# A change to a kernel

A Trainium2 kernel in raw Bass. Each change is traced through the code before it is run; then its result is given, and at the end why.

## The inputs

From the reference program:

~~~python
D_MODEL = 1024
BATCH = 1
SEQ = 1024
DEPTH = 1
DEC_BATCH = 8
DEC_SEQ = 4
PAST_LEN = 8192
PAGE_SIZE = 128
SSM_D_INNER = 1536
SSM_HEAD_DIM = 64
SSM_HEADS = SSM_D_INNER // SSM_HEAD_DIM
SSM_GROUPS = 4
SSM_HEADS_PER_GROUP = SSM_HEADS // SSM_GROUPS
SSM_STATE = 128
SSM_CONV = 4
SSM_CHUNK = 128
SSM_CONV_DIM = SSM_D_INNER + 2 * SSM_GROUPS * SSM_STATE
GM_WIDTH = 512
GM_GROUPS = 4
GM_GROUP_DIM = GM_WIDTH // GM_GROUPS
GM_CHUNK = 128
IN_DIM = SSM_D_INNER + SSM_CONV_DIM + SSM_HEADS + 2 * GM_WIDTH
MEM_LEN = 256
MEM_HEADS = 4
MEM_HEAD_DIM = D_MODEL // MEM_HEADS
MOE_GROUPS = 4
MOE_EXPERTS_PER_GROUP = 4
MOE_EXPERTS = MOE_GROUPS * MOE_EXPERTS_PER_GROUP
MOE_TOP_K = 2
MOE_D_FF = 512
MOE_BLOCK = 128
NORM_EPS = 1e-6
kernel_name = 'hybrid_ssd_gmlp_hmoe_decode_step'
~~~

The reference program's inputs, by name, type and shape:

~~~text
x_prompt: float32 [1, 1024, 1024]
x_sample: float32 [8, 4, 1024]
mem_prompt: float32 [1, 256, 1024]
state_ssm: float32 [1, 8, 24, 64, 128]
state_conv: float32 [1, 8, 3, 2560]
cache_mem_k: float32 [1, 8, 256, 4, 256]
cache_mem_v: float32 [1, 8, 256, 4, 256]
norm_mix: float32 [1, 1024]
w_in: float32 [1, 1024, 5144]
conv_w: float32 [1, 4, 2560]
conv_b: float32 [1, 2560]
dt_bias: float32 [1, 24]
a_log: float32 [1, 24]
d_skip: float32 [1, 24]
ssm_norm: float32 [1, 1536]
w_a_proj: float32 [1, 1536, 1024]
gm_ln_g: float32 [1, 512]
gm_ln_b: float32 [1, 512]
gm_ws: float32 [1, 4, 128, 128]
gm_bs: float32 [1, 4, 128]
w_b_proj: float32 [1, 512, 1024]
w_gate: float32 [1, 1024, 2048]
b_gate: float32 [1, 2048]
w_out: float32 [1, 1024, 1024]
norm_mem: float32 [1, 1024]
norm_memkv: float32 [1, 1024]
w_mem_q: float32 [1, 1024, 1024]
w_mem_k: float32 [1, 1024, 1024]
w_mem_v: float32 [1, 1024, 1024]
w_mem_o: float32 [1, 1024, 1024]
norm_ffn: float32 [1, 1024]
w_router_group: float32 [1, 1024, 4]
b_router_group: float32 [1, 4]
w_router_expert: float32 [1, 1024, 16]
b_router_expert: float32 [1, 4, 4]
w_expert_gate: float32 [1, 16, 1024, 512]
w_expert_up: float32 [1, 16, 1024, 512]
w_expert_down: float32 [1, 16, 512, 1024]
norm_final: float32 [1024]
~~~

## The kernel

This version passes the check below. Parts that the changes do not touch are left out, as marked.

~~~python
from contextlib import ExitStack
import numpy as np
import concourse.bass as bass
import concourse.mybir as mybir
from concourse.alu_op_type import AluOpType as ALU
ACT = mybir.ActivationFunctionType
AX = mybir.AxisListType.X
F32 = mybir.dt.float32
I32 = mybir.dt.int32
U32 = mybir.dt.uint32
F32R = mybir.dt.float32r
P = 128
BANK = 512
D = 1024
SEQ = 1024
NB, LS = 8, 4
NS = NB * LS
T = SEQ + NS
NC = SEQ // P
NT = NC + 1
# ... lines 21 to 34 left out
NE = NG * EPG
FF = 512
FK = FF // P
EPS = 1e-6
# ... lines 39 to 47 left out
    def __init__(self, eng, sem, base=0):
        self.eng, self.sem, self.base, self.n = eng, sem, base, 0
# ... lines 50 to 60 left out
        self.ctx = ExitStack()
        self.names, self.sems, self.n_out = [], [], 0
    def sb(self, name, shape, dt=F32, ctx=None):
        if name in self.names:
            name = f"{name}_{len(self.names)}"
        self.names.append(name)
        return (ctx or self.ctx).enter_context(self.nc.sbuf_tensor(name, list(shape), dt))
# ... lines 68 to 70 left out
    def alias(self, name, shape, at):
        return self.nc.alloc_sbuf_tensor_at(name, list(shape), F32R, offset=at)
    def alias32(self, name, shape, at):
        return self.nc.alloc_sbuf_tensor_at(name, list(shape), F32, offset=at)
# ... lines 75 to 77 left out
    def sem(self, name):
        s = self.nc.alloc_semaphore(name)
        self.sems.append(s)
        return s
    def keep_busy(self, bank, n):
        for _ in range(n):
            self.nc.tensor.matmul(self.psum[:, bank, 0:P], self.ident[:], self.ident[:], start=True, stop=True)
# ... lines 85 to 97 left out
    ps = g.psum
# ... lines 99 to 128 left out
def stage_norm(g, tag, x, gain, dst, tiles, x_dram=None):
    nc, ps = g.nc, g.psum
# ... lines 131 to 135 left out
        ss = g.sb("n_ss", [P, tiles], ctx=ctx)
        ms = g.sb("n_ms", [P, tiles], ctx=ctx)
        rstd = g.sb("n_rstd", [P, tiles], ctx=ctx)
        s_x = g.sem(tag + "_x_loaded")
        s_zero = g.sem(tag + "_x_padded")
        s_sq = g.sem(tag + "_squares")
        s_ms = g.sem(tag + "_means")
# ... lines 143 to 198 left out
    nc.tensor.matmul(out, ah, w_h, start=start, stop=False)
    nc.tensor.matmul(out, ah, w_l, start=False, stop=False)
    return nc.tensor.matmul(out, al, w_h, start=False, stop=stop)
# ... lines 202 to 204 left out
        self.s_w = [g.sem(f"t_w_loaded{i}") for i in range(2)]
        self.w_in = g.d["w_in"][0].rearrange("(k p) n -> p k n", p=P)
    def load(self, sp, q, col):
        sp.dma_start(self.w[:, q], self.w_in[:, :, col]).then_inc(self.s_w[q], 16)
# ... lines 209 to 215 left out
        self.s_x = [g.sem(f"r_x_loaded{i}") for i in range(self.RING)]
# ... lines 217 to 230 left out
        for name, at in VEC.items():
# ... lines 232 to 237 left out
        for dst, name in ((g.dtb[:], "dt_bias"), (g.dskip[:], "d_skip"), (g.lng[:], "gm_ln_g"),
                          (g.lnb[:], "gm_ln_b"), (g.bs[:].rearrange("p g t -> p (g t)"), "gm_bs")):
# ... lines 240 to 242 left out
        src = d["x_prompt"][0][t * P:(t + 1) * P, :] if t < NC else d["x_sample"].rearrange("b t n -> (b t) n")
        sp.dma_start(self.x[0:src.shape[0], q, :], src).then_inc(self.s_x[q], 16)
    def load(self, sp):
        self.load_x(sp, 0)
        sp.dma_start(self.gain, self.g.flat["norm_mix"].partition_broadcast(P)).then_inc(self.s_gain, 16)
        for p in range(DK // 2):
            sp.dma_start(self.w[:, 0, 2 * p:2 * p + 2, :], self.w_in[:, 2 * p:2 * p + 2, COL_V:COL_V + BANK]
                         ).then_inc(self.s_w0[p], 16)
        for t in range(1, self.RING):
            self.load_x(sp, t)
def stage_rows(g, first):
    nc, ps = g.nc, g.psum
# ... lines 255 to 259 left out
    with ExitStack() as ctx:
        wh = g.sb("r_w_high", [P, DK, BANK], F32R, ctx=ctx)
        wl = g.sb("r_w_low", [P, DK, BANK], F32R, ctx=ctx)
# ... lines 263 to 266 left out
        junk = zs[:, 0:2, :].rearrange("p b n -> p (b n)")
# ... lines 268 to 275 left out
        ah, al = g.acs_parts
        s_at, s_ahr, s_alr, s_ast = (g.sem("r_acs_" + n) for n in ("turned", "high", "low", "stored"))
        s_sq, s_ms, s_xr, s_xn, s_tr, s_xz = (g.sem("r_x_" + n) for n in (
            "squared", "mean", "rstd", "normed", "turned", "padded"))
        s_w = [g.sem(f"r_w_loaded{i}") for i in range(2)]
# ... lines 281 to 295 left out
        s_hh, s_hl = g.sem("r_act_high"), g.sem("r_act_low")
        s_wh, s_wl, s_wf = g.sem("r_w_high_ready"), g.sem("r_w_low_ready"), g.sem("r_w_parts_used")
        s_dh, s_dl = g.sem("r_wdt_high_ready"), g.sem("r_wdt_low_ready")
        s_vt, s_stt, s_ve, s_aexp = g.sem("r_vec_turned"), g.sem("r_state_turned"), g.sem("r_vec_read"), g.sem("r_alog_exp")
        s_hr, s_vs = g.sem("r_sample_raw"), g.sem("r_sample_v_stored")
        PW, VB = 4, 5
# ... lines 302 to 475 left out
            def square(t):
                act.wait_ge(first.s_x[t % RING], 16 * (t // RING + 1))
                if t:
                    act.wait_ge(s_sq, t)
                nc.scalar.activation(junk, x[:, t % RING, :], ACT.Square, accum_out=xs[:, t:t + 1]).then_inc(s_sq, 1)
# ... lines 481 to 546 left out
            def normed(t):
                dve.wait_ge(s_xr, t + 1)
                nc.vector.scalar_tensor_tensor(x[:, t % RING, :], x[:, t % RING, :], xs[:, t:t + 1], gr,
                                               ALU.mult, ALU.mult).then_inc(s_xn, 1)
# ... lines 551 to 654 left out
    nc, ps = g.nc, g.psum
# ... lines 656 to 658 left out
        w, s_w = first.w, first.s_w
        wh = g.sb("t_w_high", [P, 2, DK, P], F32R, ctx=ctx)
        wl = g.sb("t_w_low", [P, 2, DK, P], F32R, ctx=ctx)
# ... lines 662 to 670 left out
        s_wh, s_wl = g.sem("t_w_high_ready"), g.sem("t_w_low_ready")
# ... lines 672 to 898 left out
def stage_ssd(g):
    nc, ps = g.nc, g.psum
    hh, hl = g.hT_high, g.hT_low
    w_gate = g.d["w_gate"][0].rearrange("(k p) n -> p k n", p=P)
    XW = R * HD
# ... lines 904 to 922 left out
        y = g.sb("s_y", [P, 2, XW], ctx=ctx)
# ... lines 924 to 926 left out
        junk = g.sb("s_junk", [P, XW], ctx=ctx)
        h = g.sb("s_h", [P, G, XW], ctx=ctx)
        ss = g.sb("s_ss", [P, G], ctx=ctx)
        rs = g.sb("s_rs", [P, G], ctx=ctx)
        wh = g.sb("s_w_high", [P, 2, DK, P], F32R, ctx=ctx)
        wl = g.sb("s_w_low", [P, 2, DK, P], F32R, ctx=ctx)
# ... lines 933 to 935 left out
        s_dl = [g.sem(f"s_sums_loaded{i}") for i in range(2)]
# ... lines 937 to 939 left out
        s_xr, s_e, s_ss, s_yn, s_ye = (g.sem("s_" + x) for x in (
            "x_rows", "exp", "squares", "y_normed", "yT_written"))
        s_mn, s_cbm, s_att, s_y1, s_y2, s_h = (g.sem("s_" + x) for x in (
            "differences_clamped", "cb_masked", "att", "y1", "y2", "h_updated"))
        s_xdd, s_hd, s_y3, s_yz, s_ms, s_rs = (g.sem("s_" + x) for x in (
            "xdd", "h_decayed", "y3", "yz", "mean", "rstd"))
        s_ht, s_ho = g.sem("s_h_turned"), g.sem("s_h_rows_ready")
        s_w = [g.sem(f"s_w_loaded{i}") for i in range(2)]
        s_wh, s_wl = g.sem("s_w_high_ready"), g.sem("s_w_low_ready")
# ... lines 949 to 970 left out
            def load(c, gg):
                x = g.x_scr[c].rearrange("p f t -> p f t")
                sp.dma_start(xin[:, gg, 0:3, :], x[:, 3 * gg:3 * gg + 3, :]).then_inc(s_in[gg], 16)
                sp.dma_start(xin[:, gg, 3:5, :], x[:, XF + gg:CF:G, :]).then_inc(s_in[gg], 16)
# ... lines 975 to 1264 left out
def stage_ssd_sample(g, merge):
    nc, ps, c = g.nc, g.psum, NC
    XW = R * HD
    gain = VEC["ssm_norm"]
    RING, OUTS, PT = 5, 3, 3
    h_in = g.d["state_ssm"][0].rearrange("b (h e) p n -> h (e p) b n", e=P // HD)
    h_out = g.out["ssm_s"].rearrange("b (f p) n -> f p b n", p=P)
    XR, BR, XG, CB, AC, TA, YO, YD = 0, 3, 4, 5, 6, 7, 4, 7
# ... lines 1273 to 1296 left out
        junk = g.sb("q_junk", [P, XW], ctx=ctx)
        ss = g.sb("q_ss", [P, 1], ctx=ctx)
# ... lines 1299 to 1312 left out
        s_y, s_sq, s_ms, s_rs, s_yn, s_yt = (g.sem("q_" + x) for x in (
            "y_chain", "squares", "mean", "rstd", "y_normed", "y_turned"))
# ... lines 1315 to 1317 left out
            def load(u):
                sp.dma_start(h0[:, u % RING], h_in[u]).then_inc(s_h0[u % RING], 16)
# ... lines 1320 to 1522 left out
class MergeIn:
    KT = XF + GMF
    KS = (slice(XF, KT), slice(0, XF))
    def __init__(self, g, at):
        self.g, self.at = g, at
        self.w = g.alias32("m_w", [P, self.KT, P], at)
        self.s_w = [g.sem(f"m_w_loaded{i}") for i in range(2)]
        self.s_yb = [g.sem(f"q_prompt_y_loaded{i}") for i in range(3)]
        self.s_ho = [g.sem(f"q_h_stored{i}") for i in range(3)]
        self.src = [g.d[n][0].rearrange("(k p) n -> p k n", p=P) for n in ("w_b_proj", "w_a_proj")]
    def load(self, sp, f, q):
        sp.dma_start(self.w[:, self.KS[q]], self.src[q][:, :, bass.ds(f * P, P)]).then_inc(self.s_w[q], 16)
def stage_merge(g, first, query_w):
    nc, ps, d = g.nc, g.psum, g.d
    yh, yl = g.y_parts
    uh, ul = g.u_parts
    KT, KS = first.KT, first.KS
# ... lines 1540 to 1542 left out
        wh = g.sb("m_w_high", [P, KT, P], F32R, ctx=ctx)
        wl = g.sb("m_w_low", [P, KT, P], F32R, ctx=ctx)
        gt = g.sb("m_gates", [P, 2, T], ctx=ctx)
        mo = g.sb("m_out", [P, 2, T], ctx=ctx)
        s_w, s_yb, s_ho = first.s_w, first.s_yb, first.s_ho
# ... lines 1548 to 1550 left out
        s_wh, s_wl = g.sem("m_w_high_ready"), g.sem("m_w_low_ready")
# ... lines 1552 to 1671 left out
def stage_out_query(g, x, x_dram, w, qT, qT_at, kv_at, mem):
    nc, ps, d = g.nc, g.psum, g.d
    wv = d["w_out"][0].rearrange("(k p) n -> p k n", p=P)
    wq = d["w_mem_q"][0].rearrange("(k p) n -> p k n", p=P)
    PW, AP_, MB, TB = 4, 3, 4, 6
    TPP = NT // AP_
    QC = P // NS
    with ExitStack() as ctx:
        wh = g.alias("v_w_high", [P, DK, BANK], qT_at + DK * BANK * 4)
        wl = g.alias("v_w_low", [P, DK, BANK], kv_at)
        act_T, al = g.R1T, g.R1_low
        ah = g.sb("v_act_high", [P, DK, T], F32R, ctx=ctx)
        xn = g.sb("v_xn", [P, 2, D], ctx=ctx)
        gr = g.sb("v_gain", [P, D], ctx=ctx)
        ss = g.sb("v_squares", [P, NT], ctx=ctx)
# ... lines 1687 to 1690 left out
        s_w = [[g.sem(f"v_w_loaded{j}_{p}") for p in range(PW)] for j in range(2)]
        s_x, s_gr = g.sem("v_x_loaded"), g.sem("v_gain_loaded")
# ... lines 1693 to 1695 left out
        s_z, s_az, s_mm, s_ad, s_ah, s_al, s_wh, s_wl, s_wf = (g.sem("v_" + n) for n in (
            "x_padded", "act_padded", "product", "added", "act_high", "act_low", "w_high", "w_low", "w_parts_used"))
        s_sq, s_ms, s_rs, s_xn, s_tr, s_hh, s_hl = (g.sem("v_" + n) for n in (
            "squared", "mean", "rstd", "normed", "turned", "h_high", "h_low"))
# ... lines 1700 to 1841 left out
            def square(c):
                act.wait_ge(s_ad, order(1, c) + 1)
                if c >= 2:
                    act.wait_ge(s_tr, c - 1)
                nc.scalar.activation(xn[:, c % 2, :], x[:, c, :], ACT.Square, accum_out=ss[:, c:c + 1]).then_inc(s_sq, 1)
            def h_high(c):
                act.wait_ge(s_tr, c + 1)
                nc.scalar.activation(ah[:, :, cols(c)], turned(c), ACT.Copy).then_inc(s_hh, 1)
# ... lines 1850 to 1904 left out
            def normed(c):
                dve.wait_ge(s_rs, c + 1)
                nc.vector.scalar_tensor_tensor(xn[:, c % 2, :], x[:, c, :], ss[:, c:c + 1], gr[:],
                                               ALU.mult, ALU.mult).then_inc(s_xn, 1)
# ... lines 1909 to 1954 left out
        self.rows = g.alias32("km_rows", [P, MT, D], rows_at)
# ... lines 1956 to 1958 left out
        self.s_gr, self.s_w = g.sem("k_gain_loaded"), g.sem("k_first_w_loaded")
        self.s_sq, self.s_ms, self.s_rs, self.s_xn = (g.sem("k_" + x) for x in ("squared", "mean", "rstd", "normed"))
    def load(self, sp):
        d = self.g.d
        for t in range(MT):
            sp.dma_start(self.rows[:, t, :], d["mem_prompt"][0][t * P:(t + 1) * P, :]).then_inc(self.s_mem[t], 16)
        sp.dma_start(self.gain, self.g.flat["norm_memkv"].partition_broadcast(P)).then_inc(self.s_gr, 16)
        wk = d["w_mem_k"][0].rearrange("(k p) n -> p k n", p=P)
        for p in range(self.EARLY):
            sp.dma_start(self.w[:, p], wk[:, 2 * p:2 * p + 2, 0:BANK]).then_inc(self.s_w, 16)
def stage_memory(g, kT, vr, first):
    nc, ps, d = g.nc, g.psum, g.d
    wkv = [d[n][0].rearrange("(k p) n -> p k n", p=P) for n in ("w_mem_k", "w_mem_v")]
    KT, PB, RING, PW = 0, 4, 4, 4
# ... lines 1973 to 2019 left out
            def product(n):
                j, t = n // MT, n % MT
                pe.wait_ge(s_ml, min(n + 1, MT))
                if n >= 4:
                    pe.wait_ge(s_ev, n - 3)
                for k in range(DK):
                    if t == 0 and k % 2 == 0:
                        pe.wait_ge(s_wl, PW * j + k // 2 + 1)
                    mm = matmul3(nc, ps[:, PB + n % 4, :], mh[:, k, t * P:(t + 1) * P], ml_[:, k, t * P:(t + 1) * P],
                                 wh[:, j % 2, k, :], wl[:, j % 2, k, :], k == 0, k == DK - 1)
                mm.then_inc(s_mm, 1)
# ... lines 2031 to 2094 left out
def stage_attention(g, qT, kT, vr, oT, mem_o):
# ... lines 2096 to 2100 left out
    with ExitStack() as ctx:
# ... lines 2102 to 2125 left out
            def load(ring, src, n, sem):
                sp.dma_start(ring[:, n % 2], src[n].rearrange("(t p) n -> p t n", p=P)).then_inc(sem[n % 2], 16)
# ... lines 2128 to 2235 left out
        def _(act):
            def exp(m):
                for i in range(2):
# ... lines 2239 to 2241 left out
                    nc.scalar.activation(pr[:, m % 2, i, :], ps[:, S + m % 2, i * ML:(i + 1) * ML], ACT.Exp,
                                         bias=nb[:, m % 2, i:i + 1], scale=SCALE,
                                         accum_out=sm[:, m % 2, i:i + 1]).then_inc(s_e, 1)
# ... lines 2245 to 2254 left out
            def sample_exp(n):
                act.wait_ge(t_nb, n + 1)
                nc.scalar.activation(prs[:], ps[:, SS, 0:ML], ACT.Exp, bias=st[:, 1:2], scale=SCALE,
                                     accum_out=st[:, 2:3]).then_inc(t_e, 1)
# ... lines 2259 to 2270 left out
        def _(dve):
# ... lines 2272 to 2277 left out
            def normed(m):
                q = m % 2
                dve.wait_ge(s_e, 2 * m + 2)
                nc.vector.reciprocal(ri[:, q, :], sm[:, q, :]).then_inc(s_ri, 1)
                dve.wait_ge(s_ri, m + 1)
                nc.vector.tensor_tensor(pr[:, q], pr[:, q], last(ri[:, q, :], ML), ALU.mult).then_inc(s_pn, 1)
# ... lines 2284 to 2332 left out
def stage_o_router(g, act_T, w, x, m):
    nc, ps, d = g.nc, g.psum, g.d
    NR = NG + NE
    PW, MB, TQ, LG, PR, CN, TB = 4, 4, 4, 6, 7, 0, 1
# ... lines 2337 to 2341 left out
    with ExitStack() as ctx:
        wh = g.sb("o_w_high", [P, DK, BANK], F32R, ctx=ctx)
        wl = g.sb("o_w_low", [P, DK, BANK], F32R, ctx=ctx)
        ah = g.sb("o_act_high", [P, DK, TP], F32R, ctx=ctx)
        al = g.R1_low
# ... lines 2347 to 2349 left out
        ss = g.sb("o_ss", [P, NT], ctx=ctx)
# ... lines 2351 to 2375 left out
        dst = g.sb("o_dest", [P, 2, NT], ctx=ctx)
# ... lines 2377 to 2392 left out
        s_gr, s_w, s_xst = g.sem("o_gain_loaded"), g.sem("o_w_loaded"), [g.sem(f"o_xg_stored{i}") for i in range(2)]
        s_res = [g.sem(f"o_residual_stored{i}") for i in range(NT)]
        s_mm, s_ad, s_ah, s_al, s_wh, s_wl, s_wf = (g.sem("o_" + n) for n in (
            "product", "added", "act_high", "act_low", "w_high", "w_low", "w_parts_used"))
        s_sq, s_ms, s_rstd, s_xg = g.sem("o_squares"), g.sem("o_means"), g.sem("o_rstd_ready"), g.sem("o_xg_ready")
        s_tr, s_ha, s_hd, s_lt = g.sem("o_turned"), g.sem("o_hT_even"), g.sem("o_hT_odd"), g.sem("o_tile_logits")
        s_c, s_c2, s_v, s_x, s_p, s_pr, s_tb, s_oh = (g.sem("o_" + n) for n in (
# ... lines 2400 to 2456 left out
        def _(pe):
# ... lines 2458 to 2465 left out
            def product(j, c):
# ... lines 2467 to 2540 left out
        def _(act):
# ... lines 2542 to 2549 left out
            def square(t):
                act.wait_ge(s_ad, NT + t + 1)
                if t >= 2:
                    act.wait_ge(s_tr, t - 1)
                    act.wait_ge(s_xst[t % 2], 16 * (t // 2))
                nc.scalar.activation(xg[:, t % 2, :], x[:, t, :], ACT.Square, accum_out=ss[:, t:t + 1]).then_inc(s_sq, 1)
# ... lines 2556 to 2578 left out
        def _(dve):
# ... lines 2580 to 2598 left out
            def normed(t):
                dve.wait_ge(s_rstd, t + 1)
                nc.vector.scalar_tensor_tensor(xg[:, t % 2, :], x[:, t, :], ss[:, t:t + 1], gr[:],
                                               ALU.mult, ALU.mult).then_inc(s_xg, 1)
# ... lines 2603 to 2728 left out
PC = DK * FF // 2
PIECES = 6
GU = 4
DW = PIECES - GU
def place_pieces(g):
# ... lines 2734 to 2736 left out
    g.pieces = g.big[:, 0:PIECES * PC].rearrange("p (q n) -> p q n", n=PC)
    g.s_piece = [g.sem(f"e_piece_loaded{i}") for i in range(PIECES)]
    def load_piece(sp, e, p):
        half, kt = p % 2, (DK, DK, FK)[p // 2] // 2
        src = weights[p // 2][e][:, half * kt:(half + 1) * kt, :]
        sp.dma_start(g.pieces[:, p, :].rearrange("p (k n) -> p k n", k=kt), src).then_inc(g.s_piece[p], 16)
    g.load_piece = load_piece
# ... lines 2744 to 2750 stand in the diff
        wl = g.sb("e_w_low", [P, PIECES, PC], F32R, ctx=ctx)
        tab = m.tab
        idx = g.sb("e_idx", [P, 1], U32, ctx=ctx)
        rows = g.sb("e_rows", [P, 1], U32, ctx=ctx)
        xb = g.sb("e_x", [P, D], ctx=ctx)
        xh = g.sb("e_xT_high", [P, DK, P], F32R, ctx=ctx)
        xl = g.sb("e_xT_low", [P, DK, P], F32R, ctx=ctx)
        sg = g.sb("e_silu", [P, FF], ctx=ctx)
        hh = g.sb("e_h", [P, FF], ctx=ctx)
        hth = g.sb("e_hT_high", [P, FK, P], F32R, ctx=ctx)
        htl = g.sb("e_hT_low", [P, FK, P], F32R, ctx=ctx)
        ob = g.sb("e_out", [P, D], ctx=ctx)
# ... lines 2763 to 2783 stand in the diff
        s_x = g.sem("e_x_gathered")
        s_wh, s_wl, s_dh, s_dl, s_xt, s_xh, s_xl, s_g, s_u, s_sg, s_h, s_ht, s_hh, s_hl, s_dn, s_oc, s_o, s_of = (
            g.sem("e_" + x) for x in (
                "w_high", "w_low", "down_high", "down_low", "x_turned", "x_high", "x_low", "gate", "up", "silu",
                "h", "h_turned", "h_high", "h_low", "down", "out_copied", "out_stored", "out_free"))
        block = ctx.enter_context(nc.Block("experts"))
        def rows_of(c):
            return P if c < NC else NS
        def start(eng, e):
            return eng.value_load(m.start[0:1, bass.ds(e, 1)], min_val=0, max_val=NBLK)
        def more(eng, e):
            return eng.value_load(m.more[0:1, bass.ds(e, 1)], min_val=0, max_val=NBLK)
# ... lines 2796 to 2813 stand in the diff
                for p in pieces:
                    if p < GU:
                        sp.wait_ge(s_wl, (e - 1) * GU + p + 1)
                    else:
                        sp.wait_ge(s_dl, (e - 1) * DW + p - GU + 1)
                    g.load_piece(sp, e, p)
            load(1, range(GU))
# ... lines 2821 to 2837 stand in the diff
                pool.wait_ge(s_xt, b + 1)
                pool.sem_inc(s_go, 1)
                nc.gpsimd.tensor_copy(idx[:], tab[:, bass.ds(b, 1)]).then_inc(s_ix, 1)
                pool.wait_ge(s_ix, b + 1)
                pool.sem_inc(s_go, 1)
                nc.gpsimd.indirect_dma_start(
                    out=xb[:], out_offset=None, in_=g.h_scr,
                    in_offset=bass.IndirectOffsetOnAxis(ap=idx[:, 0:1], axis=0)).then_inc(s_x, 16)
            def finish(b):
# ... lines 2847 to 2851 left out
                nc.gpsimd.indirect_dma_start(
                    out=g.res_scr, out_offset=bass.IndirectOffsetOnAxis(ap=rows[:, 0:1], axis=0),
                    in_=ob[:], in_offset=None, compute_op=ALU.add).then_inc(s_o, 16)
                pool.wait_ge(s_o, b * 16 + 16)
                pool.sem_inc(s_of, 1)
            for b in range(3):
# ... lines 2858 to 2915 stand in the diff
            pe.sem_inc(s_xt, 1)
            def turn(b):
                pe.wait_ge(s_x, b * 16 + 16)
                pe.wait_ge(s_xl, b)
                for k in range(DK):
# ... lines 2921 to 2933 stand in the diff
                return mm
            def hidden(e, b):
                pe.wait_ge(s_xl, b + 1)
                pe.wait_ge(s_sg, b)
                product(GA, xh, xl, 0, DK, FF, 0, lambda i: pe.wait_ge(s_wl, e * GU + 1 + i)).then_inc(s_g, 1)
                pe.wait_ge(s_h, b)
                product(UP, xh, xl, 2, DK, FF, 0, lambda i: pe.wait_ge(s_wl, e * GU + 3 + i)).then_inc(s_u, 1)
                turn(b + 1)
            def down(e, b):
                pe.wait_ge(s_hl, b + 1)
                pe.wait_ge(s_oc, b)
# ... lines 2945 to 2979 stand in the diff
                return nc.scalar.activation(dst, src, ACT.Copy)
            def turned(b):
                act.wait_ge(s_xt, b + 2)
                act.wait_ge(s_u, b)
                copy_(xh[:].rearrange("p k t -> p (k t)"), flat(ps[:, X:X + 2, :])).then_inc(s_xh, 1)
# ... lines 2985 to 2990 left out
            def silu(b):
                act.wait_ge(s_g, b + 1)
                act.wait_ge(s_h, b)
                nc.scalar.activation(sg[:], ps[:, GA, :], ACT.Silu).then_inc(s_sg, 1)
            def h_high(b):
                act.wait_ge(s_ht, b + 1)
                act.wait_ge(s_dn, b)
                copy_(hth[:].rearrange("p k t -> p (k t)"), ps[:, HT, :]).then_inc(s_hh, 1)
            def down_parts(e):
# ... lines 3000 to 3029 stand in the diff
                if not final:
                    high(e + 1, 0)
                    high(e + 1, 1)
                turned(b + 1)
# ... lines 3034 to 3048 stand in the diff
            high(0, 1)
# ... lines 3050 to 3056 stand in the diff
                dve.wait_ge(s_xh, b + 1)
                nc.vector.tensor_tensor(xl[:].rearrange("p k t -> p (k t)"), flat(ps[:, X:X + 2, :]),
                                        xh[:].bitcast(F32).rearrange("p k t -> p (k t)"), ALU.subtract).then_inc(s_xl, 1)
            def low(e, p):
                dve.wait_ge(s_wh, e * GU + p + 1)
                nc.vector.tensor_tensor(wl[:, p, :], raw[:, p, :], wh[:, p, :].bitcast(F32),
# ... lines 3063 to 3068 left out
            def h_low(b):
                dve.wait_ge(s_hh, b + 1)
                nc.vector.tensor_tensor(htl[:].rearrange("p k t -> p (k t)"), ps[:, HT, :],
                                        hth[:].bitcast(F32).rearrange("p k t -> p (k t)"), ALU.subtract).then_inc(s_hl, 1)
            def down_parts(e):
                for p in range(GU, PIECES):
# ... lines 3075 to 3086 stand in the diff
                    low(e + 1, 1)
                gated(b)
                turned(b + 1)
# ... lines 3090 to 3124 stand in the diff
        self.row = g.sb("row", [P, NBLK + 1], ctx=ctx)
        self.tw = g.sb("tw", [P, NBLK + 2], ctx=ctx)
        self.start = g.sb("start", [P, NE], I32, ctx=ctx)
        self.more = g.sb("more", [P, NE], I32, ctx=ctx)
def build(nc, d, out, stages=99):
    g = Prog(nc, d, out, stages)
    flat = {}
# ... lines 3132 to 3144 left out
    g.res_scr = nc.dram_tensor("res_scr", [T + P, D], F32, kind="Internal").ap()
# ... lines 3146 to 3275 left out
~~~

## The check

Each version is built for the chip and then run in the instruction-level simulator with its race detector on. The run must end, and the outputs must be finite and agree with the reference within bounds. A version can fail by a data race, a semaphore race, a deadlock, NaN or inf, wrong values, a read of memory that it has not written, or a refusal by the build. The simulator fills memory that was never written with NaN and refuses most reads of bytes that still belong to an earlier tile.

## Change 1, to the kernel above

~~~diff
--- before.py
+++ after.py
@@ -2744,7 +2744,7 @@
 FAR = 65536.0
 def stage_experts(g, m):
     nc, ps, d = g.nc, g.psum, g.d
-    X, GA, UP, HT, DN = 0, 2, 3, 4, 5
+    X, GA, UP, HT, DN, SPREAD = 0, 2, 3, 4, 5, 7
     with ExitStack() as ctx:
         raw, s_w = g.pieces, g.s_piece
         wh = g.sb("e_w_high", [P, PIECES, PC], F32R, ctx=ctx)
@@ -2763,21 +2763,36 @@
         far = g.sb("e_sample_rows", [P, NBLK + 1], ctx=ctx)
         row_s = g.sb("e_sample_row", [P, NBLK + 1], U32, ctx=ctx)
         free = [g.big[:, i * D:(i + 1) * D] for i in range(2 * NT)]
-        held = GU * PC // D
+        held = DW * PC // D
         kept = PIECES * PC // D
-        x = free[kept:] + free[0:NT - (2 * NT - kept)]
-        gf, rr, r1, ly = free[held - 4:held]
-        junk = g.sb("e_y_squares", [P, 2, D], ctx=ctx)
-        ss = g.sb("e_squares", [P, NT + 2], ctx=ctx)
-        rows0, idx_s, idx_s1 = (g.sb("e_" + n, [P, 1], U32, ctx=ctx) for n in ("rows_last", "idx_sample", "idx_sample_before"))
+        raw_l = g.big[:, 0:DW * PC].rearrange("p (q n) -> p q n", n=PC)
+        wl_l = g.alias("e_last_down_low", [P, DW, PC], g.big_at)
+        wh_l = g.alias("e_last_down_high", [P, DW, PC], g.big_at + kept * D * 4)
+        x = free[kept + held:] + free[held:kept]
+        x, gf = x[0:NT], x[NT]
+        order = [NC] + list(range(NC))
+        groups = (order[0:2], order[2:5], order[5:8], order[8:9])
+        rr, r1 = (g.sb("e_" + n, [P, D], ctx=ctx) for n in ("last_rows", "before_rows"))
+        ss = g.sb("e_squares", [P, NT + 3], ctx=ctx)
+        rows0, rows1, idx_s, idx_s1 = (g.sb("e_" + n, [P, 1], U32, ctx=ctx) for n in (
+            "rows_last", "rows_before", "idx_sample", "idx_sample_before"))
+        to_p, to_s = (g.sb("e_" + n, [P, 1], U32, ctx=ctx) for n in ("before_to_prompt", "before_to_sample"))
+        row_l, row_b, far_b, tw_l, tw_b, both = (g.sb("e_" + n, [P, 1], ctx=ctx) for n in (
+            "row_last", "row_before", "sample_row_before", "weight_last", "weight_before", "in_both"))
+        diag = g.sb("e_rows_diagonal", [P, P], ctx=ctx)
+        same = g.sb("e_same_row", [P, P], ctx=ctx)
         s_far, s_main, s_gf, s_rr = (g.sem("e_" + n) for n in ("sample_rows", "others_added", "gain_loaded", "last_rows_gathered"))
         s_l = [g.sem(f"e_x_loaded{i}") for i in range(NT)]
-        s_fo = g.sem("e_y_stored")
+        s_dw = [g.sem(f"e_last_down_loaded{i}") for i in range(DW)]
+        s_fs, s_fo = g.sem("e_y_sample_stored"), g.sem("e_y_stored")
         s_ss, s_ms, s_rs, s_y = (g.sem("e_y_" + n) for n in ("squares", "mean", "rstd", "ready"))
-        s_last, s_la, s_lx = (g.sem("e_last_" + n) for n in ("out", "added", "indices"))
-        s_r1 = g.sem("e_before_rows_gathered")
-        s_lss, s_lms, s_lrs, s_ly, s_lo = ([g.sem(f"e_{w}_{n}") for w in ("before", "last")] for n in (
-            "squares", "mean", "rstd", "ready", "stored"))
+        s_lx, s_dg, s_rt, s_sm, s_to = (g.sem("e_" + n) for n in (
+            "last_indices", "rows_diagonal", "rows_spread", "same_rows", "before_targets"))
+        s_d0, s_ob0, s_ov, s_rp, s_fin, s_fss = (g.sem("e_last_" + n) for n in (
+            "down_half", "before_half", "shared", "rows_ready", "sum", "sum_squares"))
+        s_r1, s_r1a, s_bss = g.sem("e_before_rows_gathered"), g.sem("e_before_added"), g.sem("e_before_squares")
+        s_lms, s_lrs, s_ly, s_lo = ([g.sem(f"e_{w}_{n}") for w in ("before", "last")] for n in (
+            "mean", "rstd", "ready", "stored"))
         s_ix = g.sem("e_idx_ready")
         s_rw = g.sem("e_rows_ready")
         s_go = g.sem("e_waited")
@@ -2796,18 +2811,23 @@
         def within(b):
             return nc.s_assert_within(b, 0, NBLK - 2, skip_runtime_bounds_check_because=(
                 "an expert's blocks are at most its slots over 128 and one more, NBLK - 1 in all"))
-        def each_block(eng, plain, last_of):
+        def each_block(eng, plain, last_of, at_last):
             def expert(e, final):
                 first, n = start(eng, e), more(eng, e)
                 with eng.If(n > 0):
                     with eng.Fori(0, n) as i:
-                        plain(e, i, within(first + i))
+                        plain(e, i, within(first + i), final)
                 last_of(e, n, within(first + n), final)
             with eng.Fori(0, NE - 1) as e:
                 expert(e, False)
+            at_last()
             expert(NE - 1, True)
         def flat(ap):
             return ap.rearrange("p b t -> p (b t)")
+        def spans(i):
+            cols = [c for c in groups[i] if c < NC]
+            return [(cols[0], cols[-1] + 1, P)] + [(NC, NT, NS)] * (NC in groups[i])
+        rstds = [sum(len(spans(q)) for q in range(i + 1)) for i, q in enumerate(groups) for _ in q]
         @block.sync
         def _(sp):
             def load(e, pieces):
@@ -2821,17 +2841,23 @@
             with sp.Fori(0, NE - 2) as e:
                 load(e + 2, range(GU))
                 load(e + 1, range(GU, PIECES))
-            load(NE - 1, range(GU, PIECES))
+            down_w = d["w_expert_down"][0].rearrange("e (k p) n -> e p k n", p=P)[NE - 1]
+            for i in range(DW):
+                sp.wait_ge(s_wl, (NE - 1) * GU + i + 1)
+                sp.dma_start(raw_l[:, i, :].rearrange("p (k n) -> p k n", n=D),
+                             down_w[:, i * (FK // 2):(i + 1) * (FK // 2), :]).then_inc(s_dw[i], 16)
             sp.wait_ge(s_wl, NE * GU)
+            sp.wait_ge(s_dl, (NE - 1) * DW)
             sp.dma_start(gf, g.flat["norm_final"].partition_broadcast(P)).then_inc(s_gf, 16)
             sp.wait_ge(s_main, 1)
-            for c in range(NT):
+            for c in order:
                 sp.dma_start(x[c][0:rows_of(c)], g.res_scr[c * P:c * P + rows_of(c), :]).then_inc(s_l[c], 16)
-            for c in range(NT):
-                sp.wait_ge(s_y, c + 1)
+            for i, c in enumerate(order):
+                sp.wait_ge(s_y, i + 1)
                 dst = g.out["y_p"][c * P:(c + 1) * P, :] if c < NC else g.out["y_s"]
-                sp.dma_start(dst, x[c][0:rows_of(c)]).then_inc(s_fo, 16)
-            sp.wait_ge(s_fo, 16 * NT)
+                sp.dma_start(dst, x[c][0:rows_of(c)]).then_inc(s_fo if c < NC else s_fs, 16)
+            sp.wait_ge(s_fs, 16)
+            sp.wait_ge(s_fo, 16 * NC)
         @block.gpsimd
         def _(pool):
             def gather(b):
@@ -2858,58 +2884,70 @@
                 gather(b)
             nb = within(start(pool, NE - 1) + more(pool, NE - 1))
             before = within(nb - 1)
+            pool.wait_ge(s_far, 3)
+            for dst, src, b in ((row_l, m.row, nb), (row_b, m.row, before), (far_b, far, before), (tw_l, m.tw, within(nb + 1)), (tw_b, m.tw, nb),
+                                (rows0, tab, nb), (rows1, tab, before), (idx_s, row_s, nb)):
+                nc.gpsimd.tensor_copy(dst[:], src[:, bass.ds(b, 1)]).then_inc(s_lx, 1)
+            pool.wait_ge(s_lx, 8)
+            nc.gpsimd.tensor_scalar(diag[:], g.ident[:], row_l[:, 0:1], None, ALU.mult).then_inc(s_dg, 1)
             with pool.Fori(0, before) as b:
                 gather(b + 3)
                 finish(b)
             pool.sem_inc(s_main, 1)
-            gather(nb + 2)
+            nc.gpsimd.indirect_dma_start(
+                out=rr[:], out_offset=None, in_=g.res_scr,
+                in_offset=bass.IndirectOffsetOnAxis(ap=rows0[:, 0:1], axis=0)).then_inc(s_rr, 16)
+            nc.gpsimd.indirect_dma_start(
+                out=r1[:], out_offset=None, in_=g.res_scr,
+                in_offset=bass.IndirectOffsetOnAxis(ap=rows1[:, 0:1], axis=0)).then_inc(s_r1, 16)
+            def factors(i):
+                for c, (lo, hi, n) in enumerate(spans(i)):
+                    s = ss[0:n, lo:hi]
+                    pool.wait_ge(s_ss, sum(len(q) for q in groups[0:i + 1]))
+                    nc.gpsimd.tensor_scalar(s, s, 1.0 / D, EPS, ALU.mult, ALU.add).then_inc(s_ms, 1)
+                for c, (lo, hi, n) in enumerate(spans(i)):
+                    s = ss[0:n, lo:hi]
+                    pool.wait_ge(s_ms, sum(len(spans(q)) for q in range(i + 1)))
+                    nc.gpsimd.tensor_tensor(s, s, g.mhalf[0:n, 0:hi - lo], ALU.pow).then_inc(s_rs, 1)
+            def factor(i):
+                s = ss[:, NT + i:NT + i + 1]
+                nc.gpsimd.tensor_scalar(s, s, 1.0 / D, EPS, ALU.mult, ALU.add).then_inc(s_lms[i], 1)
+                pool.wait_ge(s_lms[i], 1 + i)
+                nc.gpsimd.tensor_tensor(s, s, g.mhalf[:, 0:1], ALU.pow).then_inc(s_lrs[i], 1)
+            def to_prompt(i, row, src):
+                nc.gpsimd.indirect_dma_start(
+                    out=g.out["y_p"], out_offset=bass.IndirectOffsetOnAxis(ap=row[:, 0:1], axis=0),
+                    in_=src[:], in_offset=None, bounds_check=SEQ - 1, oob_is_err=False).then_inc(s_lo[i], 16)
+            def to_sample(i, row, src):
+                nc.gpsimd.indirect_dma_start(
+                    out=g.out["y_s"], out_offset=bass.IndirectOffsetOnAxis(ap=row[:, 0:1], axis=0),
+                    in_=src[:], in_offset=None, bounds_check=NS - 1, oob_is_err=False).then_inc(s_lo[i], 16)
+            factors(0)
+            pool.wait_ge(s_r1, 16)
             pool.wait_ge(s_oc, nb)
             pool.sem_inc(s_go, 1)
-            nc.gpsimd.tensor_copy(rows[:], tab[:, bass.ds(before, 1)]).then_inc(s_lx, 1)
-            nc.gpsimd.tensor_copy(rows0[:], tab[:, bass.ds(nb, 1)]).then_inc(s_lx, 1)
-            pool.wait_ge(s_far, 3)
-            nc.gpsimd.tensor_copy(idx_s1[:], row_s[:, bass.ds(before, 1)]).then_inc(s_lx, 1)
-            nc.gpsimd.tensor_copy(idx_s[:], row_s[:, bass.ds(nb, 1)]).then_inc(s_lx, 1)
-            pool.wait_ge(s_lx, 4)
-            for c in range(NT):
-                pool.wait_ge(s_l[c], 16)
-            nc.gpsimd.indirect_dma_start(
-                out=g.res_scr, out_offset=bass.IndirectOffsetOnAxis(ap=rows[:, 0:1], axis=0),
-                in_=ob[:], in_offset=None, compute_op=ALU.add).then_inc(s_o, 16)
-            def scaled(c, n, squares, mean, rstd, at):
-                pool.wait_ge(squares, at + 1)
-                nc.gpsimd.tensor_scalar(ss[0:n, c:c + 1], ss[0:n, c:c + 1], 1.0 / D, EPS, ALU.mult, ALU.add).then_inc(mean, 1)
-                pool.wait_ge(mean, at + 1)
-                nc.gpsimd.tensor_tensor(ss[0:n, c:c + 1], ss[0:n, c:c + 1], g.mhalf[0:n, 0:1], ALU.pow).then_inc(rstd, 1)
-            def written(i, row, row_in_sample, src):
-                pool.wait_ge(s_ly[i], 1)
-                nc.gpsimd.indirect_dma_start(
-                    out=g.out["y_p"], out_offset=bass.IndirectOffsetOnAxis(ap=row[:, 0:1], axis=0),
-                    in_=src, in_offset=None, bounds_check=SEQ - 1, oob_is_err=False).then_inc(s_lo[i], 16)
-                nc.gpsimd.indirect_dma_start(
-                    out=g.out["y_s"], out_offset=bass.IndirectOffsetOnAxis(ap=row_in_sample[:, 0:1], axis=0),
-                    in_=src, in_offset=None, bounds_check=NS - 1, oob_is_err=False).then_inc(s_lo[i], 16)
-                pool.wait_ge(s_lo[i], 32)
-            pool.wait_ge(s_ss, NT)
-            nc.gpsimd.tensor_scalar(ss[:, 0:NC], ss[:, 0:NC], 1.0 / D, EPS, ALU.mult, ALU.add).then_inc(s_ms, 1)
-            nc.gpsimd.tensor_scalar(ss[0:NS, NC:NT], ss[0:NS, NC:NT], 1.0 / D, EPS, ALU.mult, ALU.add).then_inc(s_ms, 1)
-            pool.wait_ge(s_ms, 2)
-            nc.gpsimd.tensor_tensor(ss[:, 0:NC], ss[:, 0:NC], g.mhalf[:, 0:NC], ALU.pow).then_inc(s_rs, 1)
-            nc.gpsimd.tensor_tensor(ss[0:NS, NC:NT], ss[0:NS, NC:NT], g.mhalf[0:NS, 0:1], ALU.pow).then_inc(s_rs, 1)
-            pool.wait_ge(s_o, nb * 16)
-            pool.sem_inc(s_of, 1)
-            nc.gpsimd.indirect_dma_start(
-                out=r1, out_offset=None, in_=g.res_scr,
-                in_offset=bass.IndirectOffsetOnAxis(ap=rows[:, 0:1], axis=0)).then_inc(s_r1, 16)
-            nc.gpsimd.indirect_dma_start(
-                out=rr, out_offset=None, in_=g.res_scr,
-                in_offset=bass.IndirectOffsetOnAxis(ap=rows0[:, 0:1], axis=0)).then_inc(s_rr, 16)
-            for i in range(2):
-                scaled(NT + i, P, s_lss[i], s_lms[i], s_lrs[i], 0)
-            pool.wait_ge(s_fo, 16 * NT)
-            written(0, rows, idx_s1, r1)
-            written(1, rows0, idx_s, ly)
-            pool.wait_ge(s_x, nb * 16 + 48)
+            nc.gpsimd.tensor_tensor(r1[:], r1[:], ob[:], ALU.add).then_inc(s_r1a, 1)
+            factors(1)
+            pool.wait_ge(s_bss, 1)
+            factor(0)
+            factors(2)
+            factors(3)
+            pool.wait_ge(s_fss, 2)
+            nc.gpsimd.tensor_tensor(ss[:, NT + 1:NT + 2], ss[:, NT + 1:NT + 2], ss[:, NT + 2:NT + 3], ALU.add).then_inc(s_lms[1], 1)
+            pool.wait_ge(s_lms[1], 1)
+            factor(1)
+            pool.wait_ge(s_to, 2)
+            pool.wait_ge(s_fs, 16)
+            pool.wait_ge(s_ly[0], 1)
+            to_sample(0, to_s, r1)
+            pool.wait_ge(s_ly[1], 1)
+            to_sample(1, idx_s, rr)
+            pool.wait_ge(s_fo, 16 * NC)
+            to_prompt(0, to_p, r1)
+            to_prompt(1, rows0, rr)
+            pool.wait_ge(s_lo[0], 32)
+            pool.wait_ge(s_lo[1], 32)
+            pool.wait_ge(s_x, nb * 16 + 32)
             pool.sem_inc(s_go, 1)
         @block.tensor
         def _(pe):
@@ -2921,13 +2959,13 @@
                     tr = nc.tensor.transpose(ps[:, X + k // 4, (k % 4) * P:(k % 4 + 1) * P],
                                              xb[:, k * P:(k + 1) * P], g.ident[:])
                 tr.then_inc(s_xt, 1)
-            def product(bank, ah, al, p, kt, n, col, split):
+            def product(bank, ah, al, p, kt, n, col, split, w=(wh, wl)):
                 for k in range(kt):
                     half = k // (kt // 2)
                     if k % (kt // 2) == 0:
                         split(half)
                     q, at = p + half, (k % (kt // 2)) * n + col
-                    w_h, w_l = wh[:, q, at:at + BANK], wl[:, q, at:at + BANK]
+                    w_h, w_l = (t[:, q, at:at + BANK] for t in w)
                     nc.tensor.matmul(ps[:, bank, :], ah[:, k, :], w_h, start=(k == 0), stop=False)
                     nc.tensor.matmul(ps[:, bank, :], ah[:, k, :], w_l, start=False, stop=False)
                     mm = nc.tensor.matmul(ps[:, bank, :], al[:, k, :], w_h, start=False, stop=(k == kt - 1))
@@ -2945,35 +2983,67 @@
                 for j in range(2):
                     mm = product(DN + j, hth, htl, 4, FK, D, j * BANK,
                                  lambda i: pe.wait_ge(s_dl, e * DW + 1 + i))
+                    if j == 0:
+                        mm.then_inc(s_d0, 1)
                 mm.then_inc(s_dn, 1)
+            def last_down_half(j):
+                mm = product(DN + j, hth, htl, 0, FK, D, j * BANK,
+                             lambda i: pe.wait_ge(s_dl, (NE - 1) * DW + 1 + i), (wh_l, wl_l))
+                mm.then_inc(s_d0 if j == 0 else s_dn, 1)
+            def last_down(b):
+                pe.wait_ge(s_hl, b + 1)
+                pe.wait_ge(s_oc, b)
+                for j in range(2):
+                    last_down_half(j)
+            def shared(b, j):
+                if j == 0:
+                    pe.wait_ge(s_xl, b + 2)
+                    pe.wait_ge(s_ob0, 1)
+                else:
+                    pe.wait_ge(s_oc, b)
+                nc.tensor.matmul(ps[:, X + j, :], same[:], ob[:, j * BANK:(j + 1) * BANK], start=True, stop=True).then_inc(s_ov, 1)
             def turn_h(b):
                 pe.wait_ge(s_h, b + 1)
                 pe.wait_ge(s_hl, b)
                 for k in range(FK):
                     tr = nc.tensor.transpose(ps[:, HT, k * P:(k + 1) * P], hh[:, k * P:(k + 1) * P], g.ident[:])
                 tr.then_inc(s_ht, 1)
-            def others(e, first):
+            def others(e, first, down_of):
                 n = more(pe, e)
                 with pe.If(n > 0):
                     with pe.Fori(0, n) as i:
                         b = within(first + i)
                         hidden(e, b + 1)
-                        down(e, b)
+                        down_of(b)
                         turn_h(b + 1)
             g.keep_busy(UP, 23)
             turn(0)
             g.keep_busy(UP, 6)
             hidden(0, 0)
+            pe.wait_ge(s_dg, 1)
+            nc.tensor.matmul(ps[:, SPREAD, 0:P], g.ones[:], diag[:], start=True, stop=True).then_inc(s_rt, 1)
             turn_h(0)
-            others(0, 0)
-            with pe.Fori(0, NE - 1) as e:
+            others(0, 0, lambda b: down(0, b))
+            with pe.Fori(0, NE - 2) as e:
                 b = within(start(pe, e) + more(pe, e))
                 hidden(e + 1, b + 1)
                 down(e, b)
                 turn_h(b + 1)
-                others(e + 1, b + 1)
-            g.keep_busy(UP, 28)
-            down(NE - 1, within(start(pe, NE - 1) + more(pe, NE - 1)))
+                others(e + 1, b + 1, lambda b: down(e + 1, b))
+            b = within(start(pe, NE - 2) + more(pe, NE - 2))
+            hidden(NE - 1, b + 1)
+            down(NE - 2, b)
+            turn_h(b + 1)
+            others(NE - 1, b + 1, last_down)
+            nb = within(start(pe, NE - 1) + more(pe, NE - 1))
+            pe.wait_ge(s_sm, 1)
+            shared(nb, 0)
+            g.keep_busy(SPREAD, 6)
+            pe.wait_ge(s_hl, nb + 1)
+            pe.wait_ge(s_oc, nb)
+            last_down_half(0)
+            shared(nb, 1)
+            last_down_half(1)
         @block.scalar
         def _(act):
             def copy_(dst, src):
@@ -3000,30 +3070,47 @@
                 act.wait_ge(s_dn, start(act, e))
                 high_down(e, 4)
                 high_down(e, 5)
-            def out(n, done):
+            def out(n):
                 act.wait_ge(s_dn, n)
                 act.wait_ge(s_of, n)
                 nc.scalar.activation(ob[:], flat(ps[:, DN:DN + 2, :]), ACT.Copy,
-                                     scale=m.tw[:, bass.ds(n, 1)]).then_inc(done, 1)
-            def square(c):
+                                     scale=m.tw[:, bass.ds(n, 1)]).then_inc(s_oc, 1)
+            def out_half(n, j, halves, done):
+                act.wait_ge(halves, n)
+                act.wait_ge(s_of, n)
+                act.wait_ge(s_lx, 8)
+                nc.scalar.activation(ob[:, j * BANK:(j + 1) * BANK], ps[:, DN + j, :], ACT.Copy,
+                                     scale=tw_b[:, 0:1]).then_inc(done, 1)
+            junk = (flat(ps[:, GA:GA + 2, :]), xb[:])
+            def square(i, b):
+                c = order[i]
                 n = rows_of(c)
                 act.wait_ge(s_l[c], 16)
-                if c >= 2:
-                    act.wait_ge(s_ss, c - 1)
-                nc.scalar.activation(junk[0:n, c % 2, :], x[c][0:n], ACT.Square, accum_out=ss[0:n, c:c + 1]).then_inc(s_ss, 1)
+                if i == 0:
+                    act.wait_ge(s_h, b + 1)
+                if i >= 2:
+                    act.wait_ge(s_ss, i - 1)
+                nc.scalar.activation(junk[i % 2][0:n], x[c][0:n], ACT.Square, accum_out=ss[0:n, c:c + 1]).then_inc(s_ss, 1)
             def last_squares():
-                act.wait_ge(s_r1, 16)
+                act.wait_ge(s_r1a, 1)
                 act.wait_ge(s_ss, NT)
-                nc.scalar.activation(junk[:, 0, :], r1, ACT.Square, accum_out=ss[:, NT:NT + 1]).then_inc(s_lss[0], 1)
-                act.wait_ge(s_la, 1)
-                nc.scalar.activation(junk[:, 1, :], ob[:], ACT.Square, accum_out=ss[:, NT + 1:NT + 2]).then_inc(s_lss[1], 1)
-            def plain(e, i, b):
+                nc.scalar.activation(junk[1], r1[:], ACT.Square, accum_out=ss[:, NT:NT + 1]).then_inc(s_bss, 1)
+                for j in range(2):
+                    act.wait_ge(s_fin, j + 1)
+                    nc.scalar.activation(junk[0][:, j * BANK:(j + 1) * BANK], rr[:, j * BANK:(j + 1) * BANK], ACT.Square,
+                                         accum_out=ss[:, NT + 1 + j:NT + 2 + j]).then_inc(s_fss, 1)
+            def last_high():
+                for i in range(DW):
+                    act.wait_ge(s_dw[i], 16)
+                    copy_(wh_l[:, i, :], raw_l[:, i, :]).then_inc(s_dh, 1)
+            def plain(e, i, b, final):
                 silu(b)
                 turned(b + 1)
                 with act.If(b > 0):
-                    out(b, s_oc)
-                with act.If(i < 1):
-                    down_parts(e)
+                    out(b)
+                if not final:
+                    with act.If(i < 1):
+                        down_parts(e)
                 h_high(b)
             def last_of(e, n, b, final):
                 silu(b)
@@ -3034,15 +3121,20 @@
                 if not final:
                     high(e + 1, 2)
                     high(e + 1, 3)
-                with act.If(b > 0):
-                    out(b, s_oc)
-                with act.If(n < 1):
-                    down_parts(e)
-                h_high(b)
-                if final:
-                    for c in range(NT):
-                        square(c)
-                    out(b + 1, s_last)
+                if not final:
+                    with act.If(b > 0):
+                        out(b)
+                    with act.If(n < 1):
+                        down_parts(e)
+                    h_high(b)
+                else:
+                    for i in range(2):
+                        square(i, b)
+                    out_half(b, 0, s_d0, s_ob0)
+                    out_half(b, 1, s_dn, s_oc)
+                    h_high(b)
+                    for i in range(2, NT):
+                        square(i, b)
                     last_squares()
             act.sem_inc(s_of, 1)
             high(0, 0)
@@ -3050,7 +3142,7 @@
             turned(0)
             high(0, 2)
             high(0, 3)
-            each_block(act, plain, last_of)
+            each_block(act, plain, last_of, last_high)
         @block.vector
         def _(dve):
             def turned(b):
@@ -3075,12 +3167,18 @@
                     dve.wait_ge(s_dh, e * DW + p - GU + 1)
                     nc.vector.tensor_tensor(wl[:, p, :], raw[:, p, :], wh[:, p, :].bitcast(F32),
                                             ALU.subtract).then_inc(s_dl, 1)
-            def plain(e, i, b):
+            def plain(e, i, b, final):
                 gated(b)
                 turned(b + 1)
-                with dve.If(i < 1):
-                    down_parts(e)
+                if not final:
+                    with dve.If(i < 1):
+                        down_parts(e)
                 h_low(b)
+            def last_low():
+                for i in range(DW):
+                    dve.wait_ge(s_dh, (NE - 1) * DW + i + 1)
+                    nc.vector.tensor_tensor(wl_l[:, i, :], raw_l[:, i, :], wh_l[:, i, :].bitcast(F32),
+                                            ALU.subtract).then_inc(s_dl, 1)
             def last_of(e, n, b, final):
                 if not final:
                     low(e + 1, 0)
@@ -3090,35 +3188,68 @@
                 if not final:
                     low(e + 1, 2)
                     low(e + 1, 3)
-                with dve.If(n < 1):
-                    down_parts(e)
+                if not final:
+                    with dve.If(n < 1):
+                        down_parts(e)
                 h_low(b)
+            def same_rows():
+                dve.wait_ge(s_rt, 1)
+                nc.vector.tensor_scalar(same[:], ps[:, SPREAD, 0:P], row_b[:, 0:1], None, ALU.is_equal).then_inc(s_sm, 1)
+                dve.wait_ge(s_sm, 1)
+                nc.vector.tensor_reduce(both[:], same[:], AX, ALU.add).then_inc(s_sm, 1)
+                dve.wait_ge(s_sm, 2)
+                nc.vector.scalar_tensor_tensor(to_p[:], both[:], FAR, row_b[:], ALU.mult, ALU.add).then_inc(s_to, 1)
+                nc.vector.scalar_tensor_tensor(to_s[:], both[:], FAR, far_b[:], ALU.mult, ALU.add).then_inc(s_to, 1)
+            def at_last():
+                last_low()
+                same_rows()
             nc.vector.tensor_scalar(far[:], m.row[:], float(SEQ), FAR, ALU.is_lt, ALU.mult).then_inc(s_far, 1)
             dve.wait_ge(s_far, 1)
-            nc.vector.tensor_tensor(far[:], far[:], m.row[:], ALU.add).then_inc(s_far, 1)
+            nc.vector.scalar_tensor_tensor(far[:], m.row[:], -float(SEQ), far[:], ALU.add, ALU.add).then_inc(s_far, 1)
             dve.wait_ge(s_far, 2)
-            nc.vector.tensor_scalar(row_s[:], far[:], -float(SEQ), None, ALU.add).then_inc(s_far, 1)
+            nc.vector.tensor_copy(row_s[:], far[:]).then_inc(s_far, 1)
             low(0, 0)
             low(0, 1)
             turned(0)
             low(0, 2)
             low(0, 3)
-            each_block(dve, plain, last_of)
-            def normed(c):
+            each_block(dve, plain, last_of, at_last)
+            def normed(i):
+                c = order[i]
                 n = rows_of(c)
-                dve.wait_ge(s_rs, 1 if c < NC else 2)
+                dve.wait_ge(s_rs, rstds[i])
                 nc.vector.scalar_tensor_tensor(x[c][0:n], x[c][0:n], ss[0:n, c:c + 1], gf[0:n],
                                                ALU.mult, ALU.mult).then_inc(s_y, 1)
+            def rows_ready(j):
+                h = slice(j * BANK, (j + 1) * BANK)
+                if j == 0:
+                    dve.wait_ge(s_rr, 16)
+                dve.wait_ge(s_ov, j + 1)
+                nc.vector.tensor_tensor(rr[:, h], rr[:, h], ps[:, X + j, :], ALU.add).then_inc(s_rp, 1)
+            def summed(j, n):
+                h = slice(j * BANK, (j + 1) * BANK)
+                if j == 0:
+                    dve.wait_ge(s_d0, n)
+                else:
+                    dve.wait_ge(s_dn, n)
+                dve.wait_ge(s_rp, j + 1)
+                nc.vector.scalar_tensor_tensor(rr[:, h], ps[:, DN + j, :], tw_l[:, 0:1], rr[:, h],
+                                               ALU.mult, ALU.add).then_inc(s_fin, 1)
+            blocks = start(dve, NE - 1) + more(dve, NE - 1) + 1
             dve.wait_ge(s_gf, 16)
-            for c in range(NT):
-                normed(c)
-            dve.wait_ge(s_last, 1)
-            dve.wait_ge(s_rr, 16)
-            nc.vector.tensor_tensor(ob[:], ob[:], rr, ALU.add).then_inc(s_la, 1)
-            dve.wait_ge(s_lrs[0], 1)
-            nc.vector.scalar_tensor_tensor(r1, r1, ss[:, NT:NT + 1], gf, ALU.mult, ALU.mult).then_inc(s_ly[0], 1)
-            dve.wait_ge(s_lrs[1], 1)
-            nc.vector.scalar_tensor_tensor(ly, ob[:], ss[:, NT + 1:NT + 2], gf, ALU.mult, ALU.mult).then_inc(s_ly[1], 1)
+            for i in range(2):
+                normed(i)
+            rows_ready(0)
+            normed(2)
+            rows_ready(1)
+            summed(0, blocks)
+            normed(3)
+            summed(1, blocks)
+            for i in range(4, NT):
+                normed(i)
+            for i, t in enumerate((r1, rr)):
+                dve.wait_ge(s_lrs[i], 1)
+                nc.vector.scalar_tensor_tensor(t[:], t[:], ss[:, NT + i:NT + i + 1], gf, ALU.mult, ALU.mult).then_inc(s_ly[i], 1)
 class Tables:
     def __init__(self, g, ctx):
         self.tab = g.sb("tab", [P, NBLK + 1], U32, ctx=ctx)
~~~

### Trace

1. The hunks in order.
- Constants: `SPREAD` = PSUM bank 7.
- Layout: `held`, `raw_l`, `wl_l`, `wh_l`, `x`, `gf`, `order`, `groups`; `rr` and `r1` become own tiles; new [P,1] tiles, `diag`, `same`; new semaphores.
- Helpers: `each_block` gets `at_last`; `spans`, `rstds`.
- Sync: last expert's down pieces go to `raw_l`; loads and stores follow `order`; `s_fs` is split from `s_fo`.
- Pool: eight early copies, `diag`; gathers of `rr` and `r1`; the last two blocks no longer accumulate in DRAM; grouped factors; four scatters.
- PE: `s_d0`, `last_down`, `shared`, the spread matmul, expert 14 unrolled.
- ScalarE: `out_half`, junk in banks 2-3 and `xb`, `last_high`.
- VectorE: `last_low`, `same_rows`, `rows_ready`, `summed`.

2. Layout. PC = 8*512/2 = 2048, so a piece is two D-wide slots; kept = 12, held = 4. `raw_l` and `wl_l` are slots 0-3, `wh_l` is 12-15, `x[0]`, `x[1]` are 16, 17, `x[2]`..`x[8]` are 4-10 and `gf` is 11. Only `raw_l` and `wl_l` overlap: `last_low` subtracts in place, element on itself, after `s_dh` says the high copy was taken. `g.big_at` is defined in lines left out.

3. Are slots overwritten early? `raw_l` piece i waits `s_wl` >= 60+i+1, so expert 15's raw piece i has been consumed. `gf` and `x` wait `s_wl` >= 64 and `s_dl` >= 30, so pieces 2-3 of expert 15 and 4-5 of expert 14 are consumed. The removed `load(NE - 1, range(GU, PIECES))` leaves no later DMA into 8-11. Closed.

4. Down counts. Experts 0-14 give `s_dh` and `s_dl` 30; `last_high` and `last_low` give 31, 32. PE waits (NE-1)*DW+1+i = 31, 32. `product` with p = 0 indexes q = 0, 1 of the two-piece tensors, column at most 1024+512+512 = 2048. `last_high` on ScalarE waits for `s_dw`, which needs VectorE's `low(15, 0..1)` in expert 14's `last_of`; that code needs ScalarE only up to its `h_high`, issued before `last_high`. No cycle.

5. Gathers. Three initial plus `before` = nb-1 make nb+2; the last wait is nb*16+32 = 16*(nb+2). `turn(nb+1)` also needs 16*(nb+2). Matches. `xb` as junk: ScalarE's `turned(nb+1)` waits `s_xt` >= nb+3, which the initial increment plus turns 0..nb+1 reaches only after PE has read `xb`. Banks 2-3 as junk: `act.wait_ge(s_h, b + 1)` puts VectorE's gate product of block nb earlier, and `keep_busy(UP, 28)` is gone. Even squares use banks 2-3, odd use `xb`, with `s_ss` i-1 between reuses. These writes are fp32, legal for ScalarE into PSUM.

6. `ob` and DN. `s_d0` gets one increment per block, nb after block nb-1, nb+1 after the last. `out_half(nb, ...)` reads bank 5 after `s_d0` nb and bank 6 after `s_dn` nb; `s_of` reaches 1+(nb-1) = nb. PE rewrites DN only after `s_oc` nb, set by the second half. Could `s_oc` pass with the first half unread? The Trainium skill states that ScalarE's queue is strict FIFO; the second copy is later on it, and `shared(nb, 0)` has additionally waited `s_ob0`. Pool reads both halves on `s_oc` alone, which rests on that FIFO order.

7. X banks. `shared` waits `s_xl` >= nb+2, the VectorE read of `turn(nb+1)`, itself after ScalarE's read. Bank 0 is written after `s_ob0`, bank 1 after `s_oc`; VectorE reads bank j after `s_ov` j+1. Bank 7: the spread matmul, VectorE's compare at `s_rt`, then `keep_busy(SPREAD, 6)` after PE waited `s_sm` 1. No collision.

8. Early spread matmul. PE waits `s_dg` after `hidden(0, 0)`. Pool must first pass `gather(2)`, which needs `s_xt` 3; that is `turn(1)`, at the end of `hidden(0, 0)`. Pool then waits `s_far` 3, VectorE's opening three instructions. No cycle. `row_b` on VectorE is ordered through `s_lx` 8, `s_dg`, `s_rt`. `g.ones` must be a [P, P] tile of matching dtype; its definition is left out.

9. Arithmetic. ones.T @ diag gives row_l[j] in every partition, so same[i, j] = (row_l[j] == row_b[i]). `matmul(lhsT=same, rhs=ob)` gives out[j] = sum over i of same[i, j]*ob[i], the before-block share of last row j. Then `rr` = residual + that + tw_l*DN, with tw index nb+1 for block nb and nb for block nb-1, as `out(n)` pairs block n-1 with tw[n]. `both` pushes shared before-rows out of bounds by FAR. Row ids are small integers, exact in fp32. `far` now holds row-1024, plus 65536 for prompt rows; `row_s` copies it. `within(nb + 1)` can name NBLK-1 in the extreme case, inside `tw`'s NBLK+2 columns, and the runtime check is skipped.

10. Could padding slots put NaN in the shared product, since 0*NaN spreads? How pad rows are filled is left out. Yet `xb` already feeds the products of every block of the passing version, so non-finite pad rows would likely already have shown there.

11. Factors. Groups are (8,0), (1,2,3), (4,5,6), (7); span counts 2,1,1,1, so `s_ms` and `s_rs` run 2,3,4,5 and `rstds` = 2,2,3,3,3,4,4,4,5. Squares awaited: 2,5,8,9. `factor(0)` waits `s_lms[0]` 1; for the last, the add makes 1 and `factor(1)` waits 2. All RAWs on Pool have a wait.

12. Tail deadlock? ScalarE's `square(0)` needs `s_main`, which needs `finish(nb-2)` and so `out(nb-1)`, issued a block earlier. VectorE: `normed(2)` needs `s_rs` 3, so squares to five, after `h_high(nb)`; Pool's `r1` add, behind `factors(0)`, needs `s_r1` 16 and `s_oc` nb. `summed(0)` precedes `normed(4)`; ScalarE waits `s_fin` after `s_bss`, and Pool reaches `factors(2)` on `s_bss`. VectorE then waits `s_lrs`, from `s_fss` 2, from `s_fin` 2. The chain ends.

13. The scatters. `to_sample(0)` and `to_sample(1)` are in flight together on `y_s`, likewise the two `to_prompt` on `y_p`; the old wait of 32 between blocks is gone. The Trainium skill says two DMAs through the same engine are not ordered, so without a wait between them only disjointness helps. Shared rows were moved out of bounds in `to_p` and `to_s`, so no byte is written twice. Against sync's stores, `s_fs` 16 and `s_fo` 128 come first. A detector that took whole tensors would object; the bytes themselves do not meet.

14. Space. Removed junk is 8 KiB; `rr` and `r1` return 8 KiB; `diag` and `same` add 1 KiB. Known tiles: 72 (big) + 96 (high and low) + 24 + 8 + 1 = 201 KiB of about 208; the rest is left out, so no total forms. Growth is about 1 KiB. The added semaphores, about eleven, cannot be totalled either.

15. Weighing. No certain fault appears. The riskiest accesses are the unordered scatters to `y_p` and `y_s`, closed by the `both[:], FAR` lines. Residual doubts are detector granularity there, then unseen `g.ones` and space. The forecast is a pass.

Verdict before the run: it passes the check (chance of passing: 70 in 100).

### Result

The version passed the check. It also gave the right result on a Trainium2 chip.

## Why change 1 passed

A near version failed with a semaphore race:

~~~text
SemaphoreRace: Activation (I-13384) waits for semaphore $105 e_piece_loaded4 >= 240, which can be met by SP (I-12119) (incremented it to 240) and also by SP (I-12131) (incremented it to 256): on hardware the wait may pass after either.
~~~

From that version to this one:

~~~diff
--- before.py
+++ after.py
@@ -2784,4 +2784,5 @@
         s_far, s_main, s_gf, s_rr = (g.sem("e_" + n) for n in ("sample_rows", "others_added", "gain_loaded", "last_rows_gathered"))
         s_l = [g.sem(f"e_x_loaded{i}") for i in range(NT)]
+        s_dw = [g.sem(f"e_last_down_loaded{i}") for i in range(DW)]
         s_fs, s_fo = g.sem("e_y_sample_stored"), g.sem("e_y_stored")
         s_ss, s_ms, s_rs, s_y = (g.sem("e_y_" + n) for n in ("squares", "mean", "rstd", "ready"))
@@ -2845,5 +2846,5 @@
                 sp.wait_ge(s_wl, (NE - 1) * GU + i + 1)
                 sp.dma_start(raw_l[:, i, :].rearrange("p (k n) -> p k n", n=D),
-                             down_w[:, i * (FK // 2):(i + 1) * (FK // 2), :]).then_inc(s_w[GU + i], 16)
+                             down_w[:, i * (FK // 2):(i + 1) * (FK // 2), :]).then_inc(s_dw[i], 16)
             sp.wait_ge(s_wl, NE * GU)
             sp.wait_ge(s_dl, (NE - 1) * DW)
@@ -3101,5 +3102,5 @@
             def last_high():
                 for i in range(DW):
-                    act.wait_ge(s_w[GU + i], NE * 16)
+                    act.wait_ge(s_dw[i], 16)
                     copy_(wh_l[:, i, :], raw_l[:, i, :]).then_inc(s_dh, 1)
             def plain(e, i, b, final):
~~~

The easiest break is the early load of the last expert's down weights. It goes into `raw_l`, so sync waits only `s_wl` >= 61 and 62. The replaced `load(NE - 1, range(GU, PIECES))` waited `s_dl` >= 29 and 30, after ScalarE had taken expert 14's pieces. In ScalarE's `last_of`, `high(e + 1, 0)` comes before `down_parts(e)` under `act.If(n < 1)`. With e = 14 and n = 0, `s_wl` can reach 61 while the wait for expert 14's down piece is still ahead.

The near version put the early load on `s_w[GU + i]`. Expert 14 brings that semaphore to 15*16 = 240 and the last load to 256. The message names exactly this: ScalarE's wait for `e_piece_loaded4 >= 240` can be met at 240 or 256. The wait is likely the one inside `high_down(e, 4)`, whose body is left out.

Here `.then_inc(s_dw[i], 16)` and `act.wait_ge(s_dw[i], 16)` give each load its own semaphore. The rule comes from the message; the Trainium skill agrees, since two DMAs in flight on one semaphore can fill a count early. The near version on a chip: not run.

The trace in hindsight. The forecast was right. One clause of step 1 is false: it says the last two blocks no longer accumulate in DRAM, but the removed code already added the last block on chip (`nc.vector.tensor_tensor(ob[:], ob[:], rr, ALU.add)`), so only the block before it stopped accumulating there. No conclusion rests on that clause. Step 4 came nearest: it named the `s_dw` wait but checked it only for a cycle and missed why expert 15's load could not stay on the piece semaphore. Step 3 held the needed count, `s_wl` 61, without asking who still waited at 240.

Step 13 carried the main doubt; the result settles that the checker accepts the unordered scatters. It also settles space and semaphore count in step 14, and `g.ones` in step 8. Step 10 rested on left-out padding lines and an analogy; outputs were finite for these inputs. Step 2 left `g.big_at` unseen, and it proved consistent. Step 6 rested on ScalarE's FIFO order.

To carry over. When a change moves a DMA earlier by giving it another buffer, check whether an older wait on its completion semaphore can still be pending on any branch, a zero-trip one included; if so, and if the load's increment is not ordered after the increments that this wait counts, the load needs its own semaphore or a wait before it that gives that order.
